# A change to a kernel

A Trainium2 kernel in Tile. Each change is traced through the code before it is run; then its result is given, and at the end why.

## The inputs

From the reference program:

~~~python
D_MODEL = 1024
BATCH = 1
SEQ = 128
DEPTH = 1
DEC_BATCH = 1
DEC_SEQ = 512
PAST_LEN = 256
GRID_W = 64
ML_HEADS = 4
ML_HEAD_DIM = D_MODEL // ML_HEADS
ML_WIDTH = ML_HEADS * ML_HEAD_DIM
DA_HEADS = 8
DA_HEAD_DIM = D_MODEL // (2 * DA_HEADS)
DA_V_DIM = 2 * DA_HEAD_DIM
DA_QK_WIDTH = 2 * DA_HEADS * DA_HEAD_DIM
DA_WIDTH = DA_HEADS * DA_V_DIM
D_FF = 2816
N_MOD = 9
N_GATE_COLS = 4 * ML_HEADS
CHUNK = 128
Q_BLOCK = 128
ROPE_BASE = 10000.0
EPS = 1e-6
IN_SIZES = (ML_WIDTH, ML_WIDTH, ML_WIDTH, ML_WIDTH, N_GATE_COLS,
            DA_QK_WIDTH, DA_QK_WIDTH, DA_WIDTH, D_MODEL, D_MODEL)
D_IN = 4 * ML_WIDTH + N_GATE_COLS + 2 * DA_QK_WIDTH + DA_WIDTH + 2 * D_MODEL
kernel_name = 'diffusion_hybrid_mlstm_diffattn_step'
~~~

The reference program's inputs, by name, type and shape:

~~~text
x_prompt: float32 [1, 128, 1024]
x_sample: float32 [1, 512, 1024]
c: float32 [1, 1024]
cache_k: float32 [1, 1, 256, 8, 2, 64]
cache_v: float32 [1, 1, 256, 8, 128]
state_C: float32 [1, 1, 2, 4, 256, 256]
state_n: float32 [1, 1, 2, 4, 256]
state_m: float32 [1, 1, 2, 4]
c_ctx: float32 [1024]
w_ada: float32 [1, 1024, 9216]
b_ada: float32 [1, 9216]
g_norm: float32 [1, 3, 1024]
ffn1_w1: float32 [1, 1024, 2816]
ffn1_w3: float32 [1, 1024, 2816]
ffn1_w2: float32 [1, 2816, 1024]
ffn2_w1: float32 [1, 1024, 2816]
ffn2_w3: float32 [1, 1024, 2816]
ffn2_w2: float32 [1, 2816, 1024]
w_in: float32 [1, 1024, 9232]
b_gate: float32 [1, 16]
g_qn: float32 [1, 64]
g_kn: float32 [1, 64]
lam_q1: float32 [1, 64]
lam_k1: float32 [1, 64]
lam_q2: float32 [1, 64]
lam_k2: float32 [1, 64]
g_sub: float32 [1, 128]
g_mh: float32 [1, 4, 256]
w_br_m: float32 [1, 1024, 1024]
w_br_d: float32 [1, 1024, 1024]
w_out: float32 [1, 1024, 1024]
~~~

## The kernel

This version passes the check below. Parts that the changes do not touch are left out, as marked.

~~~python
from contextlib import ExitStack
import concourse.bass as bass
import concourse.tile as tile
from concourse import mybir
from concourse._compat import with_exitstack
F32 = mybir.dt.float32
F32R = mybir.dt.float32r
AF = mybir.ActivationFunctionType
ALU = mybir.AluOpType
AX = mybir.AxisListType
PSUM = bass.MemoryType.PSUM
DRAM = bass.MemoryType.DRAM
D = 1024
F = 2816
NS = 512
NP = 128
T = NS + NP
HALF = T // 2
KT = D // 128
FB = F // 256
EPS = 1e-6
LAM_INIT = 0.8 - 0.6
SEGS = (((0, HALF, 0),), ((HALF, NS, 0), (NS, T, 1)))
NEG = -1.0e30
@with_exitstack
def tile_trunk(ctx: ExitStack, tc: tile.TileContext, a: dict):
    nc = tc.nc
    act = nc.scalar.activation
    vec = nc.vector
    pool_e = nc.gpsimd
    def tt(eng, out, in0, in1, op):
        eng.tensor_tensor(out=out, in0=in0, in1=in1, op=op)
    def stt(out, in0, scalar, in1, op0, op1):
        vec.scalar_tensor_tensor(out=out, in0=in0, scalar=scalar, in1=in1, op0=op0, op1=op1)
    def ts(out, in0, s1, op0, s2=None, op1=None):
        if s2 is None:
            vec.tensor_scalar(out=out, in0=in0, scalar1=s1, scalar2=None, op0=op0)
# ... lines 38 to 44 stand in the diff
    hp = ctx.enter_context(tc.tile_pool(name="hh", bufs=1))
    dp = ctx.enter_context(tc.tile_pool(name="scratch", bufs=1, space=DRAM))
    def load(pool, shape, src, **kw):
        t = pool.tile(shape, F32, **kw)
        nc.sync.dma_start(out=t, in_=src)
        return t
    cT = load(cp, [128, KT, 2], a["cT"], name="cT")
    sel = load(cp, [128, 2], a["sel"], name="sel")
    b_ada = load(cp, [128, 72], a["b_ada"], name="b_ada")
    g_norm = load(cp, [128, 3, KT], a["g_norm"], name="g_norm")
    ones = cp.tile([128, 128], F32, name="ones")
    vec.memset(ones, 1.0)
    ident = cp.tile([128, 128], F32, name="ident")
    identr = cp.tile([128, 128], F32R, name="identr")
    mod = cp.tile([128, 72, 2], F32, name="mod")
    scale = cp.tile([128, 3, KT, 2], F32, name="scale")
    half_m = cp.tile([128, 2, KT, 2], F32, name="half_m")
    def m_of(j):
        return mod[:, j * KT : (j + 1) * KT, :]
# ... lines 64 to 69 stand in the diff
        raw = load_raw(src)
        act(h, raw, AF.Copy)
        tt(l_eng or pool_e, lo, raw, h.bitcast(F32), ALU.subtract)
        return h, lo
    def split_w(src, pool=None, tag="w", l_eng=None):
        p = pool or wp
        h = p.tile([128, 2048], F32R, tag=tag + "H", name="wH")
        lo = p.tile([128, 2048], F32R, tag=tag + "L", name="wL")
        return split_into(h, lo, src, l_eng)
    def mm3(ps, lh, ll, rh, rl, first, last):
        nc.tensor.matmul(ps, lh, rh, start=first, stop=False)
        nc.tensor.matmul(ps, lh, rl, start=False, stop=False)
        nc.tensor.matmul(ps, ll, rh, start=False, stop=last)
    def newton_rsqrt(y, v, tmp):
# ... lines 84 to 112 stand in the diff
        for s0, s1, j in SEGS[hf]:
            t = tmp.tile([128, HALF], F32, tag="nt", name="nt", bufs=2)
            tv = t[:, : s1 - s0]
# ... lines 116 to 187 stand in the diff
                    p = psum.tile([128, 512], F32, tag="mm", name="ps_y")
                    p = p[:, :HALF]
                    for f in range(2):
# ... lines 191 to 198 stand in the diff
        fp = ph.enter_context(tc.tile_pool(name="ffn1", bufs=1))
        psum = ph.enter_context(tc.tile_pool(name="ps1", bufs=8, space=PSUM))
        x_all = xp.tile([128, KT, T], F32, name="x")
        for hf in range(2):
            nc.sync.dma_start(out=x_all[:, :, half(hf)], in_=a["x"][:, :, half(hf)])
        x = [x_all[:, d, :] for d in range(KT)]
        cpad = fp.tile([128, KT, 32], F32, name="cpad")
# ... lines 206 to 212 stand in the diff
                fp.tile([128, 2048], F32R, tag="w3H", name="w3H", bufs=2),
                fp.tile([128, 2048], F32R, tag="w3L", name="w3L", bufs=2),
# ... lines 215 to 222 stand in the diff
            t = ada_tags[k]
            raw = load(fp, [128, 2048], a["w_ada_k"][k], tag=t, name="raw_a", bufs=2 if t[:2] == "w3" else 1)
            ps = psum.tile([128, 512], F32, tag="mm", name="ps_a")
            for kk in range(KT):
                q = 32 * (kk % 4)
                nc.tensor.matmul(
# ... lines 229 to 235 stand in the diff
                nc.tensor.matmul(ps2[:, 2 * i : 2 * i + 2], mrow[:, i * 128 : (i + 1) * 128], sel, start=True, stop=True)
                ts(mod[:, ct, :], ps2[:, 2 * i : 2 * i + 2], b_ada[:, ct : ct + 1], ALU.add)
            scale_of(0, 1, k, k + 1)
            for hf in range(2):
                norm_apply(x, 0, 0, hf, k, rs[hf], *hh, fp)
        csil = fp.tile([128, 2, D], F32, name="csil")
        junk = fp.tile([128, D], F32, name="junk")
        def mod_tile(gi):
            raw = load_raw(a["w_ada_c"][gi])
            for i in range(2):
                ct = 16 + 2 * gi + i
                for v in range(2):
                    vec.tensor_tensor_reduce(
                        out=junk, in0=raw[:, i * D : (i + 1) * D], in1=csil[:, v, :], op0=ALU.mult, op1=ALU.add,
# ... lines 250 to 256 stand in the diff
                vec.tensor_copy(identr, ident)
                act(csil, csil, AF.Silu)
# ... lines 259 to 279 stand in the diff
        p = psum.tile([128, 512], F32, tag="mm", name="ps_t")
        p = p[:, :256]
        tok = slice(i * 128, (i + 1) * 128)
        for k in range(KT):
            mm3(p, hH[:, k, tok], hL[:, k, tok], wh[:, k * 256 : (k + 1) * 256], wl[:, k * 256 : (k + 1) * 256], k == 0, k == KT - 1)
        evac(p, i)
    def feat_unit(psum, w, mt, hf, evac, z=None):
        wh, wl = w
        zH, zL = z or (hH, hL)
        cs = half(hf)
        p = psum.tile([128, 512], F32, tag="mm", name="ps_p")
        p = p[:, :HALF]
        for k in range(KT):
            col = k * 256 + mt * 128
            mm3(p, wh[:, col : col + 128], wl[:, col : col + 128], zH[:, k, cs], zL[:, k, cs], k == 0, k == KT - 1)
        evac(p, mt, hf)
# ... lines 296 to 301 stand in the diff
            if i < len(self.q) and self.q[i][2] is None:
                self.q[i][2] = split_w(self.q[i][0])
        def one(self):
            g = self.q[0]
            self.prefetch(0)
            self.prefetch(1)
            cost, f = g[1].pop(0)
            f(g[2])
            if not g[1]:
# ... lines 311 to 318 stand in the diff
                i += 1
# ... lines 320 to 326 stand in the diff
    def tok_units(psum, evac):
        return [(2.6, lambda w, i=i: tok_unit(psum, w, i, evac)) for i in range(5)]
    def feat_units(psum, evac, z=None):
        return [
            (3.3, lambda w, mt=mt, hf=hf: feat_unit(psum, w, mt, hf, evac, z)) for mt in range(2) for hf in range(2)
        ]
    aT_dram = dp.tile([128, KT, T], F32, name="aT_dram")
    zT_dram = dp.tile([128, KT, T], F32, name="zT_dram")
    v_dram = dp.tile([4, 128, 5, 256], F32, name="v_dram")
    o_dram = dp.tile([128, KT, T], F32, name="o_dram")
    gm_dram = dp.tile([128, KT, T], F32, name="gm_dram")
    gd_dram = dp.tile([128, KT, T], F32, name="gd_dram")
    nm_dram = dp.tile([64, T], F32, name="nm_dram")
# ... lines 340 to 346 left out
    psum = att.enter_context(tc.tile_pool(name="ps2", bufs=5, space=PSUM))
    ps_s = att.enter_context(tc.tile_pool(name="ps2s", bufs=1, space=PSUM))
    fill = Fill()
    def gate_rows(gt):
        raw = load(gt, [128, KT, 128], a["w_g"], name="wg_raw")
        wgH = gt.tile([128, KT, 128], F32R, name="wgH")
        wgL = gt.tile([128, KT, 128], F32R, name="wgL")
        act(wgH, raw, AF.Copy)
        tt(pool_e, wgL, raw, wgH.bitcast(F32), ALU.subtract)
        b_g = load(gt, [128, 1], a["b_gate"], name="b_g")
        m0 = load(gt, [64, 1], a["state_m"], name="m0")
        def row(name):
            return gt.tile([64, T], F32, name=name)
        fg, ig = row("fg"), row("ig")
        for hf in range(2):
            cs = half(hf)
            p = psum.tile([128, 512], F32, tag="mm", name="ps_g")
            p = p[:, :HALF]
            for k in range(KT):
                mm3(p, wgH[:, k, :], wgL[:, k, :], hH[:, k, cs], hL[:, k, cs], k == 0, k == KT - 1)
            act(fg[:, cs], p[0:64], AF.Identity, bias=b_g[0:64])
            act(ig[:, cs], p[64:128], AF.Identity, bias=b_g[64:128])
# ... lines 369 to 371 left out
        act(e, e, AF.Ln, bias=1.0)
        stt(lf, fg, 0.0, e, ALU.min, ALU.subtract)
# ... lines 374 to 377 left out
        vec.tensor_tensor_scan(out=b[0:4], data0=keep[0:4], data1=lf[0:4], initial=0.0, op0=ALU.mult, op1=ALU.add)
        vec.tensor_tensor_scan(out=b[32:36, ::-1], data0=keep[32:36, ::-1], data1=lf[32:36, ::-1], initial=0.0, op0=ALU.mult, op1=ALU.add)
        tt(vec, u, ig, b, ALU.subtract)
# ... lines 381 to 385 left out
        for d0, fl in ((0, False), (32, True)):
            r = slice(d0, d0 + 4)
            for c0, c1, init in ((0, 512, m0[r, 0:1]), (512, 640, 0.0)):
                def v(t):
                    w = t[r, c0:c1]
                    return w[:, ::-1] if fl else w
                vec.tensor_tensor_scan(out=v(M), data0=v(A), data1=v(u), initial=init, op0=ALU.add, op1=ALU.max)
# ... lines 393 to 396 left out
        tt(vec, mn, Ml, bl, ALU.add)
# ... lines 398 to 404 left out
        tt(vec, dc, MP, Ml, ALU.subtract)
# ... lines 406 to 409 left out
        ts(nM, M, -1.0, ALU.mult)
        nc.sync.dma_start(out=nm_dram, in_=nM)
        QA = gt.tile([128, T], F32, name="QA")
        QB = gt.tile([128, T], F32, name="QB")
# ... lines 414 to 416 left out
        tt(vec, r3(e), r3(u), Ml[:, :, None].to_broadcast([64, 5, 128]), ALU.subtract)
        act(QA[64:128], e, AF.Exp)
        tt(vec, r3(ig), r3(nM), MP[:, :, None].to_broadcast([64, 5, 128]), ALU.add)
        act(QB[0:64], ig, AF.Exp)
        tt(vec, b, nM, b, ALU.subtract)
# ... lines 422 to 424 left out
    def gate_cols(QA, QB):
        for i in range(5):
            p = psum.tile([128, 512], F32, tag="mm", name="ps_c")
            for j, Q in enumerate((QA, QB)):
# ... lines 429 to 460 left out
    def qk_norm_rope(raw, tab):
        A, B, g = tab
        sq = ap.tile([128, 5, 256], F32, tag="pk", name="sq", bufs=2)
        act(sq, raw, AF.Square)
        ss = ap.tile([128, 20], F32, tag="ss", name="ss", bufs=2)
        vec.tensor_reduce(out=ss, in_=sq.rearrange("p t (g d) -> p (t g) d", d=64), axis=AX.X, op=ALU.add)
        rs = rstd_of(ap, ss, 1.0 / 64, [128, 20], "qk")
# ... lines 468 to 483 left out
    def project_q(pr):
        q_tok[pr] = t = ap.tile([128, 5, 256], F32, tag="qtok", name="q_tok")
        def evac(p, i):
            act(t[:, i, :], p, AF.Copy)
            if i == 4:
                qk_norm_rope(t, tabs[0])
        return a["w_dq"][pr], tok_units(psum, evac)
    def project_k(pr):
        k_tok[pr] = t = ap.tile([128, 5, 256], F32, tag="ktok", name="k_tok")
        def evac(p, i):
            act(t[:, i, :], p, AF.Copy)
            if i == 4:
                qk_norm_rope(t, tabs[1])
                nc.sync.dma_start(out=a["new_k"][:, pr * 256 : (pr + 1) * 256], in_=t[:, 4, :])
        return a["w_dk"][pr], tok_units(psum, evac)
    def project_v(pr):
        v_tok[pr] = t = ap.tile([128, 7, 256], F32, tag="vtok", name="v_tok")
        nc.sync.dma_start(out=t[:, 4:6, :], in_=a["cache_v"][:, :, pr * 256 : (pr + 1) * 256])
        def evac(p, i):
            act(t[:, i if i < 4 else 6, :], p, AF.Copy)
            if i == 4:
                nc.sync.dma_start(out=a["new_v"][:, pr * 256 : (pr + 1) * 256], in_=t[:, 6, :])
        return a["w_dv"][pr], tok_units(psum, evac)
    class Head:
        def __init__(self, hd):
            self.hd = hd
            self.pr, self.h = divmod(hd, 2)
            self.s = {}
        def pack(self):
            hs = slice(self.h * 128, (self.h + 1) * 128)
            qv = q_tok[self.pr][:, :, hs].rearrange("p t (c d) -> p t c d", c=2)
            kv = k_tok[self.pr][:, :, hs].rearrange("p t (c d) -> p t c d", c=2)
            qpk = ap.tile([128, 5, 4, 64], F32R, tag="pk", name="qpk", bufs=2)
            act(qpk[:, :, 0::3, :], qv, AF.Copy)
            tt(vec, qpk[:, :, 1:3, :], qv, qpk[:, :, 0::3, :].bitcast(F32), ALU.subtract)
            self.qT = ap.tile([128, 2, T], F32R, tag="qT", name="qT")
            self.kH = ap.tile([128, 2, 896], F32R, tag="kH", name="kH")
            self.kL = ap.tile([128, 2, 896], F32R, tag="kL", name="kL")
            def transposes(pk, dst, cols_of, ev):
                for i0, n in ((0, 2), (2, 2), (4, 1)):
                    p = psum.tile([128, 2, 2, 128], F32R, tag="mm", name="ps_qkT")
# ... lines 525 to 529 left out
            def ev_a(o, i):
                act(o, i, AF.Copy)
# ... lines 532 to 536 left out
            for i in range(2):
                act(kpk[:, :, i::2, :], kv, AF.Copy)
            for i in range(2):
                tt(vec, kp2[:, :, i::2, :], kv, kpk[:, :, i::2, :].bitcast(F32), ALU.subtract)
            def kt(pk, dst, ev):
                for i0, n in ((0, 2), (2, 2), (4, 1)):
                    p = psum.tile([128, 2, 2, 128], F32R, tag="mm", name="ps_qkT")
# ... lines 544 to 551 left out
            act(self.kH[:, :, 512:768], ck, AF.Copy)
            tt(pool_e, self.kL[:, :, 512:768], ck, self.kH[:, :, 512:768].bitcast(F32), ALU.subtract)
            self.ao = ap.tile([128, 5, 128], F32, tag="ao", name="ao")
        def scores(self, qi):
            s = ps_s.tile([128, 1536], F32, tag="sc", name="sc")
            qs = slice(qi * 128, (qi + 1) * 128)
# ... lines 558 to 576 left out
            ts(nm, mx, -0.125, ALU.mult)
            p0 = ap.tile([128, 768], F32, tag="p0", name="p0", bufs=2)
            p1 = ap.tile([128, 768], F32, tag="p1", name="p1")
            for c, p in enumerate((p0, p1)):
                act(p[:, :w], sv[:, c, :], AF.Exp, bias=nm[:, c : c + 1], scale=0.125, accum_out=sm[:, c : c + 1])
            vec.reciprocal(rc, sm)
            stt(r, sm[:, 0:1], nlam, rc[:, 1:2], ALU.mult, ALU.mult)
            stt(p0[:, :w], p1[:, :w], r, p0[:, :w], ALU.mult, ALU.add)
            self.s[qi] = (p0, rc)
        def turn(self, qi):
# ... lines 587 to 589 left out
            for k0 in range(0, nk, 4):
                n = min(4, nk - k0)
                p = psum.tile([128, 4, 128], F32, tag="mm", name="ps_wT")
                for k in range(n):
                    nc.tensor.transpose(p[:, k, :], p0[:, (k0 + k) * 128 : (k0 + k + 1) * 128], ident)
                if k0 == 0:
                    act(wT[:, :n, :], p[:, :n, :], AF.Copy)
# ... lines 597 to 599 left out
        def values(self, qi):
            wT, rc = self.s.pop(qi)
            nk = 6 if qi < 4 else 1
            p = psum.tile([128, 512], F32, tag="mm", name="ps_o")
            p = p[:, :128]
            for k in range(nk):
                kk = k if qi < 4 else 6
                nc.tensor.matmul(p, wT[:, k, :], v_tok[self.pr][:, kk, self.h * 128 : (self.h + 1) * 128], start=k == 0, stop=k == nk - 1)
            ts(self.ao[:, qi, :], p, rc[:, 0:1], ALU.mult)
        def finish_norm(self):
            ao = self.ao
            sq = ap.tile([128, 5, 128], F32, tag="asq", name="asq")
            act(sq, ao, AF.Square)
            ss = ap.tile([128, 5], F32, tag="ass", name="ass")
            vec.tensor_reduce(out=ss, in_=sq, axis=AX.X, op=ALU.add)
            rs = rstd_of(ap, ss, 1.0 / 128, [128, 5], "ao")
            tt(vec, ao, ao, rs[:, :, None].to_broadcast([128, 5, 128]), ALU.mult)
        def finish(self):
            aT = ap.tile([128, T], F32, tag="asq", name="aT")
            for i0, n in ((0, 4), (4, 1)):
                p = psum.tile([128, 4, 128], F32, tag="mm", name="ps_aT")
                for i in range(n):
# ... lines 622 to 636 stand in the diff
    mqT, mkT = pairs("q", "mqT"), pairs("k", "mkT")
    def q_evac(h):
        return lambda p, mt, hf: act(mqT[h][:, mt, half(hf)], p, AF.Copy, scale=0.0625)
    def k_evac(h):
        return lambda p, mt, hf: vec.tensor_copy(mkT[h][:, mt, half(hf)], p)
    def v_evac(h):
        def f(p, i):
            t = ap.tile([128, HALF], F32, tag="stage", name="stage", bufs=2)
            act(t[:, 0:256], p, AF.Copy)
            nc.sync.dma_start(out=v_dram[h][:, i, :], in_=t[:, 0:256])
        return f
    def o_evac(h):
        def f(p, mt, hf):
            t = ap.tile([128, HALF], F32, tag="stage", name="stage", bufs=2)
            act(t, p, AF.Exp, scale=-1.0)
            nc.sync.dma_start(out=o_dram[:, 2 * h + mt, half(hf)], in_=t)
        return f
    heads = [Head(hd) for hd in range(8)]
    seq = [(h, qi) for h in range(8) for qi in range(5)]
    for n, (h, qi) in enumerate(seq):
        H = heads[h]
        if qi == 0:
            pr, hh_ = divmod(h, 2)
            if hh_ == 0:
                fill.granule(a["w_mq"][pr], feat_units(psum, q_evac(pr)))
                fill.granule(a["w_mk"][pr], feat_units(psum, k_evac(pr)))
                fill.granule(a["w_mv"][pr], tok_units(psum, v_evac(pr)))
            H.pack()
            if hh_ == 1:
                if pr < 3:
                    fill.granule(*project_q(pr + 1))
                    fill.granule(*project_k(pr + 1))
                fill.granule(a["w_mo"][pr], feat_units(psum, o_evac(pr)))
            fill.run(6.0)
        H.scores(qi)
        if n > 0:
            hp_, qp = seq[n - 1]
            P = heads[hp_]
            P.turn(qp)
            fill.run(3.0)
            P.values(qp)
            if qp == 4:
                P.finish_norm()
                if hp_ % 2 == 1:
                    fill.run_through(project_v(hp_ // 2 + 1))
                else:
                    fill.run(3.0)
                P.finish()
        fill.run(4.0 if qi < 4 else 1.0)
    P = heads[7]
    P.turn(4)
    fill.run(3.0)
    P.values(4)
    P.finish_norm()
    fill.drain()
# ... lines 692 to 694 left out
    mp = ml.enter_context(tc.tile_pool(name="ml", bufs=1))
    psum = ml.enter_context(tc.tile_pool(name="ps3", bufs=8, space=PSUM))
    mask = load(mp, [128, 2, 128], a["mask"], name="mask")
    def gate_evac(dst, g):
        def f(p, mt, hf):
            t = mp.tile([128, HALF], F32, tag="stage", name="stage", bufs=3)
            act(t, p, AF.Copy)
            nc.sync.dma_start(out=dst[:, 2 * g + mt, half(hf)], in_=t)
        return f
    for g in range(4):
        fill.granule(a["w_gm"][g], feat_units(psum, gate_evac(gm_dram, g)))
        fill.granule(a["w_gd"][g], feat_units(psum, gate_evac(gd_dram, g)))
    class Memory:
        def __init__(self, h):
            self.h = h
        def load(self):
# ... lines 711 to 716 left out
            for d in range(2):
# ... lines 718 to 720 left out
                tt(pool_e, self.P[:, :, d, :], self.P[:, :, d, :], mask[:, d, None, :].to_broadcast([128, 5, 128]), ALU.add)
# ... lines 722 to 725 left out
        def prep(self, i):
            h = self.h
            q, k = mqT[h], mkT[h]
            tok = slice(i * 128, (i + 1) * 128)
            p = psum.tile([128, 512], F32, tag="mm", name="ps_k")
            for dt in range(2):
                nc.tensor.transpose(p[:, dt * 128 : (dt + 1) * 128], k[:, dt, tok], ident)
            act(self.ktok[:, i, :], p[:, 0:256], AF.Copy)
            p = psum.tile([128, 512], F32, tag="mm", name="ps_st")
# ... lines 735 to 737 left out
            for d in range(2):
                act(self.P[:, i, d, :], self.P[:, i, d, :], AF.Exp, bias=cols[:, i, 0, 4 * d + h : 4 * d + h + 1])
            tt(vec, self.P[:, i], p[:, None, :].to_broadcast([128, 2, 128]), self.P[:, i], ALU.mult)
        def cell(self, i, d, accumulate, inter, update):
# ... lines 742 to 744 left out
            p1 = psum.tile([128, 512], F32, tag="mm", name="ps_n1")
            p1 = p1[:, :258]
            nc.tensor.matmul(p1, self.P[:, i, d, :], va[:, i, :], start=True, stop=True)
            tok = slice(i * 128, (i + 1) * 128)
            num = p1
            if inter:
                p2 = psum.tile([128, 512], F32, tag="mm", name="ps_n2")
# ... lines 752 to 755 left out
                act(num, p2, AF.Copy, scale=cols[:, i, 2, hd : hd + 1])
                tt(vec, num, p1, num, ALU.add)
            if update:
                wv_ = mp.tile([128, 258], F32, tag="wv", name="wv", bufs=2)
                act(wv_, va[:, i, :], AF.Copy, scale=cols[:, i, 1, hd : hd + 1])
# ... lines 761 to 764 left out
                for dt in range(2):
                    p3 = psum.tile([128, 512], F32, tag="mm", name="ps_u")
                    p3 = p3[:, :258]
                    nc.tensor.matmul(p3, self.ktok[:, i, dt * 128 : (dt + 1) * 128], wv_, start=True, stop=True)
                    if inter:
                        stt(new[:, dt, :], C[:, dt, :], decay[:, 32 * d + h, i : i + 1], p3, ALU.mult, ALU.add)
                    else:
                        act(new[:, dt, :], p3, AF.Copy)
# ... lines 773 to 784 left out
        def stats(self):
# ... lines 786 to 790 left out
            ss = mp.tile([128, 5], F32, tag="hss", name="hss")
# ... lines 792 to 795 left out
        def finish(self, i):
            hs, so = self.hs, self.so
            stt(hs[:, i, :], hs[:, i, :], self.rs[:, i : i + 1], self.g, ALU.mult, ALU.mult)
            p = psum.tile([128, 512], F32, tag="mm", name="ps_hT")
            for dt in range(2):
                nc.tensor.transpose(p[:, dt * 128 : (dt + 1) * 128], hs[:, i, dt * 128 : (dt + 1) * 128], ident)
            tok = slice(i * 128, (i + 1) * 128)
            tt(vec, so[:, :, tok], p[:, 0:256].rearrange("p (a b) -> p a b", a=2), so[:, :, tok], ALU.mult)
# ... lines 804 to 808 left out
    for i in range(5):
        mem[0].prep(i)
        fill.run(1.0)
    for h in range(4):
# ... lines 813 to 821 left out
        for j, st in enumerate(steps):
            if st[0] == 4 and st[1] == 0 and h < 3:
                mem[h + 1].load_c()
            m.cell(*st)
            if later:
                later.pop(0)()
            fill.run(2.0)
        for f in later:
            f()
        m.stats()
    fill.drain()
    y1 = pairs("q", "y1")
    x_pairs = pairs("k", "x")
    x = [x_pairs[d // 2][:, d % 2, :] for d in range(KT)]
    def operand(pool, src, tiles):
        zH, zL = tiles
        for d in range(KT):
            t = pool.tile([128, T], F32, tag="zst", name="zst", bufs=3)
            nc.sync.dma_start(out=t, in_=src[:, d, :])
            act(zH[:, d, :], t, AF.Copy)
            tt(vec if d % 2 else pool_e, zL[:, d, :], t, zH[:, d, :].bitcast(F32), ALU.subtract)
    def gate_of(pool, src, g, mt, hf):
        t = pool.tile([128, HALF], F32, tag="stage", name="sig", bufs=3)
        nc.sync.dma_start(out=t, in_=src[:, 2 * g + mt, half(hf)])
        act(t, t, AF.Sigmoid)
        return t
    def d_evac(pool, g):
        def f(p, mt, hf):
            t = gate_of(pool, gd_dram, g, mt, hf)
            tt(vec, y1[g][:, mt, half(hf)], p, t, ALU.mult)
        return f
    aHL = hh_tiles(hp)
    operand(mp, aT_dram, aHL)
    fill.granule(a["w_brd"][0], feat_units(psum, d_evac(mp, 0), aHL))
    for i in range(5):
        fill.run(3.0)
        mem[3].finish(i)
    fill.drain()
    ml.close()
    mix.close()
    psum = ctx.enter_context(tc.tile_pool(name="ps4", bufs=8, space=PSUM))
    zp = ctx.enter_context(tc.tile_pool(name="zz", bufs=1))
    with tc.tile_pool(name="gate", bufs=1) as gp:
        for g in range(1, 4):
            fill.granule(a["w_brd"][g], feat_units(psum, d_evac(gp, g), aHL))
        fill.run(13.0)
        zHL = hh_tiles(zp)
        operand(gp, zT_dram, zHL)
        fill.run(30.0)
        yH, yL = hh_tiles(hp)
        def m_evac(g):
            def f(p, mt, hf):
                cs = half(hf)
                t = gate_of(gp, gm_dram, g, mt, hf)
                tt(vec, t, p, t, ALU.mult)
                tt(vec, t, t, y1[g][:, mt, cs], ALU.add)
                d = 2 * g + mt
                act(yH[:, d, cs], t, AF.Copy)
                tt(pool_e, yL[:, d, cs], t, yH[:, d, cs].bitcast(F32), ALU.subtract)
            return f
        for g in range(4):
            fill.granule(a["w_brm"][g], feat_units(psum, m_evac(g), zHL))
        for g in range(4):
            nc.sync.dma_start(out=x_pairs[g], in_=x_dram[:, 2 * g : 2 * g + 2, :])
        fill.drain()
    with tc.tile_pool(name="ffn2", bufs=1) as fp:
        class Halves:
            def __init__(self, lo, hi):
                self.t = (lo, hi)
# ... lines 891 to 894 left out
        W = [split_w(a["w_out"][g]) for g in range(2)]
        W.append(split_w(a["w_out"][2], fp, "w2"))
        raw = load_raw(a["w_out"][3])
        t = [qk_pool.tile([128, 1024], F32R, tag=f"q{i}", name="wo") for i in range(4)]
        for i in range(2):
            r = raw[:, i * 1024 : (i + 1) * 1024]
            act(t[i], r, AF.Copy)
            tt(pool_e, t[2 + i], r, t[i].bitcast(F32), ALU.subtract)
        W.append((Halves(t[0], t[1]), Halves(t[2], t[3])))
# ... lines 904 to 915 stand in the diff
        def g_tiles2():
            return (
# ... lines 918 to 927 stand in the diff
}
def lay_out(inputs):
    import numpy as np
    i = {k: np.asarray(v) for k, v in inputs.items()}
    f32 = np.float32
    o = {}
    def cols(w):
        return w.reshape(8, 128, w.shape[1] // 256, 256).transpose(2, 1, 0, 3)
    def rows(w):
        return w.reshape(w.shape[0] // 256, 2, 128, 1024).transpose(0, 2, 1, 3)
    x = np.concatenate([i["x_sample"][0], i["x_prompt"][0]], 0)
    o["x"] = x.T.reshape(8, 128, 640).transpose(1, 0, 2)
# ... lines 940 to 948 left out
    o["b_ada"] = i["b_ada"][0].reshape(72, 128).T
# ... lines 950 to 952 left out
    o["w_ada_c"] = wa[:, 2048:].T.reshape(28, 2, 128, 1024).transpose(0, 2, 1, 3)
    for s, n in (("a", "ffn1"), ("b", "ffn2")):
        o["w1" + s] = cols(i[n + "_w1"][0])
        o["w3" + s] = cols(i[n + "_w3"][0])
        o["w2" + s] = rows(i[n + "_w2"][0])
    w = i["w_in"][0]
    at = 0
    for n, width in (("mq", 1024), ("mk", 1024), ("mv", 1024), ("mo", 1024), ("g", 16), ("dq", 1024), ("dk", 1024), ("dv", 1024), ("gm", 1024), ("gd", 1024)):
        s = w[:, at : at + width]
        at += width
        if n != "g":
            o["w_" + n] = cols(s)
            continue
# ... lines 966 to 1007 left out
    s, t = np.arange(128)[:, None], np.arange(128)[None, :]
    mask[:, 0][s > t] = NEG
    mask[:, 1][s < t] = NEG
    o["mask"] = mask
    return {k: np.ascontiguousarray(v) for k, v in o.items()}
def build(nc, shapes):
    a = {}
    for n, s in shapes.items():
# ... lines 1016 to 1022 stand in the diff
    c = r["new_c"].transpose(0, 1, 3, 2, 4).reshape(1, 1, 2, 4, 256, 258)
    return (
        y[512:].reshape(1, 128, 1024).copy(), y[:512].reshape(1, 512, 1024).copy(),
        r["new_k"].reshape(1, 1, 128, 8, 2, 64), r["new_v"].reshape(1, 1, 128, 8, 128),
        c[..., :256].copy(), c[..., 256].copy(), r["new_m"].reshape(1, 1, 2, 4),
    )
def kernel(**inputs):
    import concourse.bacc as _bacc
# ... lines 1031 to 1033 left out
    build(nc, {k: v.shape for k, v in o.items()})
    r = _run(nc, [{"in_" + k: v for k, v in o.items()}], core_ids=[0])
    return unpack({n: r.results[0]["out_" + n] for n in _OUTS})
~~~

## The check

Each version is built for the chip and then run in the instruction-level simulator with its race detector on. The run must end, and the outputs must be finite and agree with the reference within bounds. A version can fail by a data race, a semaphore race, a deadlock, NaN or inf, wrong values, a read of memory that it has not written, or a refusal by the build. The simulator fills memory that was never written with NaN and refuses most reads of bytes that still belong to an earlier tile. Tile gives a tile its slot at its first write; tiles of one tag take their slots in the order in which the code first writes them, while other ready work may be reordered; a deadlock over slots is found when the kernel is built. The race detector takes semaphore waits and drains, with what follows from them, as order. Queue order serves between TensorE's matmuls and transposes, except in the row-tile case below; on another engine it does not order a compute instruction's write after an earlier compute instruction's read, whatever the distance. It also counts as data races, when nothing orders them, two engines on one PSUM bank and 32-partition quadrant, reads included; two matmuls from different row tiles of one tiling mode into one bank and quadrant; and two Pool instructions in which different Q7 cores both read or both write the same 16 partitions, the cores being counted from each operand's start partition. A wait on an engine's compute instruction covers its earlier compute instructions. Most reads of SBUF or PSUM bytes last written under another tensor's name are refused, padding included.

## Change 1, to the kernel above

~~~diff
--- before.py
+++ after.py
@@ -38,7 +38,7 @@
         else:
             vec.tensor_scalar(out=out, in0=in0, scalar1=s1, scalar2=s2, op0=op0, op1=op1)
     def natural_log_exp():
-        nc.scalar.preload_act_table_set("natural_log_exp_and_others")
+        tc.keep_in_program_order(nc.scalar.preload_act_table_set("natural_log_exp_and_others"))
     cp = ctx.enter_context(tc.tile_pool(name="const", bufs=1))
     rawp = ctx.enter_context(tc.tile_pool(name="raw", bufs=2))
     wp = ctx.enter_context(tc.tile_pool(name="wring", bufs=2))
@@ -64,6 +64,8 @@
     def scale_of(n, j, d0=0, d1=KT):
         for v in range(2):
             stt(scale[:, n, d0:d1, v], m_of(j)[:, d0:d1, v], 1.0, g_norm[:, n, d0:d1], ALU.add, ALU.mult)
+    def half(hf):
+        return slice(hf * HALF, (hf + 1) * HALF)
     def load_raw(src):
         return load(rawp, [128, 2048], src, tag="raw", name="raw")
     def split_into(h, lo, src, l_eng=None):
@@ -84,29 +86,31 @@
         stt(tmp, y, -0.5, y, ALU.mult, ALU.mult)
         tt(vec, tmp, tmp, v, ALU.mult)
         stt(y, tmp, 1.5, y, ALU.add, ALU.mult)
-    def rstd_of(pool, ss, inv_n, shape, tag, bufs=1):
+    def rstd_of(pool, ss, inv_n, shape, tag, bufs=1, ybufs=1):
         v = pool.tile(shape, F32, tag=tag + "v", name="rv", bufs=bufs)
-        y = pool.tile(shape, F32, tag=tag + "y", name="ry", bufs=bufs)
+        y = pool.tile(shape, F32, tag=tag + "y", name="ry", bufs=max(bufs, ybufs))
         t = pool.tile(shape, F32, tag=tag + "t", name="rt", bufs=bufs)
         ts(v, ss, inv_n, ALU.mult, EPS, ALU.add)
         act(t, v, AF.Ln)
         act(y, t, AF.Exp, scale=-0.5)
         newton_rsqrt(y, v, t)
         return y
-    def norm_stats(x, hf, tmp, psum):
-        c0 = hf * HALF
-        acc = tmp.tile([128, HALF], F32, tag="nacc", name="nacc", bufs=1)
-        for d in range(KT):
-            xs = x[d][:, c0 : c0 + HALF]
+    class Stats:
+        def __init__(self, x, hf, tmp, psum):
+            self.x, self.hf, self.tmp, self.psum = x, hf, tmp, psum
+            self.acc = tmp.tile([128, HALF], F32, tag="nacc", name="nacc", bufs=2)
+        def add(self, d):
+            xs = self.x[d][:, half(self.hf)]
             if d == 0:
-                act(acc, xs, AF.Square)
-            else:
-                sq = tmp.tile([128, HALF], F32, tag="nsq", name="nsq", bufs=2)
-                act(sq, xs, AF.Square)
-                tt(vec, acc, acc, sq, ALU.add)
-        ps = psum.tile([128, 512], F32, tag="mm", name="ps_ss")
-        nc.tensor.matmul(ps[:, :HALF], ones, acc, start=True, stop=True)
-        return rstd_of(tmp, ps[:, :HALF], 1.0 / D, [128, HALF], f"n{hf}")
+                act(self.acc, xs, AF.Square)
+                return
+            sq = self.tmp.tile([128, HALF], F32, tag="nsq", name="nsq", bufs=2)
+            act(sq, xs, AF.Square)
+            tt(vec, self.acc, self.acc, sq, ALU.add)
+        def rstd(self):
+            ps = self.psum.tile([128, 512], F32, tag="mm", name="ps_ss")
+            nc.tensor.matmul(ps[:, :HALF], ones, self.acc, start=True, stop=True)
+            return rstd_of(self.tmp, ps[:, :HALF], 1.0 / D, [128, HALF], "nr", ybufs=2)
     def norm_apply(x, n, m_shift, hf, d, rs, hH, hL, tmp):
         c0 = hf * HALF
         shift = m_of(m_shift)
@@ -116,72 +120,41 @@
             stt(tv, x[d][:, s0:s1], scale[:, n, d, j : j + 1], rs[:, s0 - c0 : s1 - c0], ALU.mult, ALU.mult)
             sh = shift[:, d, j : j + 1]
             act(hH[:, d, s0:s1], tv, AF.Identity, bias=sh)
-            stt(hL[:, d, s0:s1], tv, sh, hH[:, d, s0:s1].bitcast(F32), ALU.add, ALU.subtract)
+            if d % 2 == 0:
+                stt(hL[:, d, s0:s1], tv, sh, hH[:, d, s0:s1].bitcast(F32), ALU.add, ALU.subtract)
+            else:
+                act(tv, tv, AF.Identity, bias=sh)
+                tt(pool_e, hL[:, d, s0:s1], tv, hH[:, d, s0:s1].bitcast(F32), ALU.subtract)
     def hh_tiles(pool):
         return (
             pool.tile([128, KT, T], F32R, tag="hH", name="hH"),
             pool.tile([128, KT, T], F32R, tag="hL", name="hL"),
         )
-    def norm_half(x, n, m_shift, hf, hh, tmp, psum):
-        rs = norm_stats(x, hf, tmp, psum)
-        for d in range(KT):
-            norm_apply(x, n, m_shift, hf, d, rs, *hh, tmp)
     def add_residual(x, ps, d, hf, gate):
         c0 = hf * HALF
         for s0, s1, j in SEGS[hf]:
             stt(x[d][:, s0:s1], ps[:, s0 - c0 : s1 - c0], gate[:, d, j : j + 1], x[d][:, s0:s1], ALU.mult, ALU.add)
-    def half(hf):
-        return slice(hf * HALF, (hf + 1) * HALF)
-    def ffn(x, hh, w1, w3, w2, gate, fp, psum, w3_tiles, g_tiles, before=None, first_block=None, last_half=None):
+    def ffn(x, hh, w1, w3, w2, gate, fp, psum, w3_tiles, g_tiles, between=None, first_block=None, last=None):
         hH, hL = hh
+        units = [(f, hf) for hf in range(2) for f in range(2)]
         def weights(b):
             return split_w(w1[b]), split_into(*w3_tiles(b), w3[b])
-        nxt = weights(0)
-        for b in range(FB):
-            W1, W3 = nxt
-            W2 = None if b == 0 and first_block is not None else split_w(w2[b], fp, "w2")
-            gH, gL = g_tiles()
-            units = [(f, hf) for f in range(2) for hf in range(2)]
-            def glu(f, hf, ps):
-                cs = half(hf)
-                g = fp.tile([128, HALF], F32, tag="g", name="g", bufs=2)
-                act(g, ps[0], AF.Silu)
-                tt(vec, g, ps[1], g, ALU.mult)
-                act(gH[:, f, cs], g, AF.Copy)
-                tt(vec, gL[:, f, cs], g, gH[:, f, cs].bitcast(F32), ALU.subtract)
-            def acc_tiles():
-                r = []
-                for i in range(2):
-                    p = psum.tile([128, 512], F32, tag="mm", name="ps_f")
-                    r.append(p[:, :HALF])
-                return r
-            def step(ps, f, hf, k):
-                cs = half(hf)
-                col = k * 256 + f * 128
-                for p, (wh, wl) in zip(ps, (W1, W3)):
-                    mm3(p, wh[:, col : col + 128], wl[:, col : col + 128], hH[:, k, cs], hL[:, k, cs], k == 0, k == KT - 1)
-            if b == 0 and first_block is not None:
-                ps = [acc_tiles() for _ in units[:3]]
-                for k in range(KT):
-                    first_block(k)
-                    for (f, hf), p in zip(units, ps):
-                        step(p, f, hf, k)
-                for (f, hf), p in zip(units, ps):
-                    glu(f, hf, p)
-                units = units[3:]
-                W2 = split_w(w2[b], fp, "w2")
-            for f, hf in units:
-                ps = acc_tiles()
-                for i in range(2):
-                    wh, wl = (W1, W3)[i]
-                    for k in range(KT):
-                        col = k * 256 + f * 128
-                        mm3(ps[i], wh[:, col : col + 128], wl[:, col : col + 128], hH[:, k, half(hf)], hL[:, k, half(hf)], k == 0, k == KT - 1)
-                glu(f, hf, ps)
-            if b + 1 < FB:
-                nxt = weights(b + 1)
-            if before is not None:
-                before(b)
+        def acc_tiles():
+            return [psum.tile([128, 512], F32, tag="mm", name="ps_f")[:, :HALF] for _ in range(2)]
+        def up(p, w, f, hf, k):
+            col = k * 256 + f * 128
+            cs = half(hf)
+            mm3(p, w[0][:, col : col + 128], w[1][:, col : col + 128], hH[:, k, cs], hL[:, k, cs], k == 0, k == KT - 1)
+        def glu(g2, f, hf, ps):
+            gH, gL = g2
+            cs = half(hf)
+            g = fp.tile([128, HALF], F32, tag="g", name="g", bufs=2)
+            act(g, ps[0], AF.Silu)
+            tt(vec, g, ps[1], g, ALU.mult)
+            act(gH[:, f, cs], g, AF.Copy)
+            tt(vec, gL[:, f, cs], g, gH[:, f, cs].bitcast(F32), ALU.subtract)
+        def down(b, g2, W2):
+            gH, gL = g2
             for hf in range(2):
                 cs = half(hf)
                 for d in range(KT):
@@ -191,8 +164,48 @@
                         col = f * D + d * 128
                         mm3(p, W2[0][:, col : col + 128], W2[1][:, col : col + 128], gH[:, f, cs], gL[:, f, cs], f == 0, f == 1)
                     add_residual(x, p, d, hf, gate)
+                    if b == FB - 1:
+                        last.final(d, hf)
                 if b == FB - 1:
-                    last_half(hf)
+                    last.half(hf)
+        nxt = weights(0)
+        held = None
+        for b in range(FB):
+            W = nxt
+            g2 = g_tiles()
+            todo = units
+            if b == 0 and first_block is not None:
+                todo = units[3:]
+                ps = [acc_tiles() for _ in units[:3]]
+                for k in range(KT):
+                    first_block(k)
+                    for (f, hf), p in zip(units, ps):
+                        for i in range(2):
+                            up(p[i], W[i], f, hf, k)
+                for (f, hf), p in zip(units, ps):
+                    glu(g2, f, hf, p)
+            for n, (f, hf) in enumerate(todo):
+                ps = acc_tiles()
+                for i in range(2):
+                    for k in range(KT):
+                        up(ps[i], W[i], f, hf, k)
+                glu(g2, f, hf, ps)
+                if between is not None:
+                    between(b, n)
+                if n == 0 and b + 1 < FB:
+                    nxt = weights(b + 1)
+            if b == 0 and first_block is not None:
+                held = (b, g2, split_w(w2[b], fp, "w2"))
+                continue
+            if held is None:
+                down(b, g2, split_w(w2[b], fp, "w2"))
+            elif b < FB - 1:
+                down(*held)
+                held = (b, g2, split_w(w2[b], fp, "w2"))
+            else:
+                W2 = split_w(w2[b])
+                down(*held)
+                down(b, g2, W2)
     x_dram = dp.tile([128, KT, T], F32, name="x_dram")
     with ExitStack() as ph:
         xp = ph.enter_context(tc.tile_pool(name="x1", bufs=1))
@@ -206,7 +219,12 @@
         vec.memset(cpad, 0.0)
         act(cpad[:, :, 0:2], cT, AF.Silu)
         natural_log_exp()
-        rs = [norm_stats(x, hf, fp, psum) for hf in range(2)]
+        rs = []
+        for hf in range(2):
+            st = Stats(x, hf, fp, psum)
+            for d in range(KT):
+                st.add(d)
+            rs.append(st.rstd())
         hh = hh_tiles(hp)
         def w3_tiles(b):
             return (
@@ -215,8 +233,8 @@
             )
         def g_tiles():
             return (
-                fp.tile([128, 2, T], F32R, tag="gH", name="gH"),
-                fp.tile([128, 2, T], F32R, tag="gL", name="gL"),
+                fp.tile([128, 2, T], F32R, tag="gH", name="gH", bufs=2),
+                fp.tile([128, 2, T], F32R, tag="gL", name="gL", bufs=2),
             )
         ada_tags = ("w2H", "w2L", "w3H", "w3L") * 2
         def first_block(k):
@@ -229,7 +247,7 @@
                     ps[q : q + 32, :256], cpad[:, kk, :], raw[:, kk * 256 : (kk + 1) * 256],
                     start=kk < 4, stop=kk >= 4, tile_position=(0, q),
                 )
-            mrow = fp.tile([128, 256], F32, tag="mrow", name="mrow", bufs=2)
+            mrow = fp.tile([128, 256], F32, tag="mrow", name="mrow")
             vec.tensor_copy(mrow, ps[:, :256])
             ps2 = psum.tile([128, 512], F32, tag="mm", name="ps_at")
             for i, ct in enumerate((KT + k, k)):
@@ -250,7 +268,7 @@
                         scale=1.0, scalar=0.0, accum_out=mod[:, ct, v : v + 1],
                     )
                 ts(mod[:, ct, :], mod[:, ct, :], b_ada[:, ct : ct + 1], ALU.add)
-        def mod_block(b):
+        def mod_block(b, n):
             if b == 0:
                 nc.sync.dma_start(out=csil, in_=a["c_rows"].partition_broadcast(128))
                 nc.sync.dma_start(out=ident, in_=a["ident"])
@@ -259,21 +277,30 @@
                 for gi in range(4):
                     mod_tile(gi)
                 ts(half_m[:, 0], m_of(2), 0.5, ALU.mult)
-            elif b <= 8:
-                for gi in range(3 * b + 1, 3 * b + 4):
-                    mod_tile(gi)
-            if b == 8:
+                return
+            i = 4 * (b - 1) + n
+            if i < 24:
+                mod_tile(4 + i)
+            if i == 23:
                 scale_of(1, 4)
                 scale_of(2, 7)
                 ts(half_m[:, 1], m_of(8), 0.5, ALU.mult)
         hh2 = []
-        def last_half(hf):
-            if hf == 0:
-                natural_log_exp()
-                hh2.extend(hh_tiles(hp))
-            norm_half(x, 1, 3, hf, hh2, fp, psum)
-            nc.sync.dma_start(out=x_dram[:, :, half(hf)], in_=x_all[:, :, half(hf)])
-        ffn(x, hh, a["w1a"], a["w3a"], a["w2a"], half_m[:, 0], fp, psum, w3_tiles, g_tiles, mod_block, first_block, last_half)
+        stats = []
+        class ToMixing:
+            def final(self, d, hf):
+                if d == 0:
+                    stats.append(Stats(x, hf, fp, psum))
+                stats[hf].add(d)
+            def half(self, hf):
+                if hf == 0:
+                    natural_log_exp()
+                    hh2.extend(hh_tiles(hp))
+                rs = stats[hf].rstd()
+                for d in range(KT):
+                    norm_apply(x, 1, 3, hf, d, rs, *hh2, fp)
+                nc.sync.dma_start(out=x_dram[:, :, half(hf)], in_=x_all[:, :, half(hf)])
+        ffn(x, hh, a["w1a"], a["w3a"], a["w2a"], half_m[:, 0], fp, psum, w3_tiles, g_tiles, mod_block, first_block, ToMixing())
     hH, hL = hh2
     def tok_unit(psum, w, i, evac):
         wh, wl = w
@@ -296,6 +323,7 @@
     class Fill:
         def __init__(self):
             self.q = []
+            self.due = 0.0
         def granule(self, src, units):
             self.q.append([src, list(units), None])
         def prefetch(self, i):
@@ -311,8 +339,9 @@
                 self.q.pop(0)
             return cost
         def run(self, us):
-            while us > 0 and self.q:
-                us -= self.one()
+            self.due += us
+            while self.due > 0 and self.q:
+                self.due -= self.one()
         def run_through(self, granule):
             i = 0
             while i < len(self.q) and self.q[i][2] is not None:
@@ -320,7 +349,7 @@
             g = [granule[0], list(granule[1]), None]
             self.q.insert(i, g)
             while g[1]:
-                self.one()
+                self.due -= self.one()
         def drain(self):
             while self.q:
                 self.one()
@@ -622,15 +651,17 @@
                     nc.tensor.transpose(p[:, i, :], self.ao[:, i0 + i, :], ident)
                 act(aT[:, i0 * 128 : (i0 + n) * 128], p.rearrange("p a b -> p (a b)")[:, : n * 128], AF.Copy, scale=gs)
             nc.sync.dma_start(out=aT_dram[:, self.hd, :], in_=aT)
-    for p in (project_q, project_k, project_v):
-        fill.granule(*p(0))
+    (src_q, u_q), (src_k, u_k) = project_q(0), project_k(0)
+    w_q, w_k = split_w(src_q), split_w(src_k)
+    for w, units in ((w_q, u_q[:2]), (w_k, u_k[:2]), (w_q, u_q[2:]), (w_k, u_k[2:])):
+        for _, f in units:
+            f(w)
     with tc.tile_pool(name="gates", bufs=1) as gt:
+        fill.granule(*project_v(0))
         fill.prefetch(0)
-        fill.run(2 * 2.6)
         Q = gate_rows(gt)
-        fill.run(20.0)
+        fill.drain()
         gate_cols(*Q)
-        fill.drain()
     qk_pool = ctx.enter_context(tc.tile_pool(name="mlqk", bufs=1, side="right"))
     def pairs(tag, name):
         return [qk_pool.tile([128, 2, T], F32, tag=f"{tag}{i}", name=name) for i in range(4)]
@@ -904,12 +935,19 @@
         m5 = m_of(5)
         hh = hh_tiles(zp)
         for hf in range(2):
+            st = Stats(x, hf, fp, psum)
+            def evac(p, mt, hf):
+                d = 2 * g + mt
+                add_residual(x, p, d, hf, m5)
+                st.add(d)
             for g in range(4):
                 for mt in range(2):
-                    feat_unit(psum, W[g], mt, hf, lambda p, mt, hf: add_residual(x, p, 2 * g + mt, hf, m5), (yH, yL))
+                    feat_unit(psum, W[g], mt, hf, evac, (yH, yL))
             if hf == 0:
                 natural_log_exp()
-            norm_half(x, 2, 6, hf, hh, fp, psum)
+            rs = st.rstd()
+            for d in range(KT):
+                norm_apply(x, 2, 6, hf, d, rs, *hh, fp)
         def w3_tiles2(b):
             t = hp.tile([128, 2, 2048], F32R, tag=("hH", "hL")[b % 2], name="w3")
             return t[:, 0], t[:, 1]
@@ -918,10 +956,12 @@
                 qk_pool.tile([128, 2, T], F32R, tag="q0", name="gH"),
                 qk_pool.tile([128, 2, T], F32R, tag="q1", name="gL"),
             )
-        def store(hf):
-            for d in range(KT):
+        class Store:
+            def final(self, d, hf):
                 nc.sync.dma_start(out=a["y"][:, d, half(hf)], in_=x[d][:, half(hf)])
-        ffn(x, hh, a["w1b"], a["w3b"], a["w2b"], half_m[:, 1], fp, psum, w3_tiles2, g_tiles2, last_half=store)
+            def half(self, hf):
+                pass
+        ffn(x, hh, a["w1b"], a["w3b"], a["w2b"], half_m[:, 1], fp, psum, w3_tiles2, g_tiles2, last=Store())
 _OUTS = {
     "y": (128, 8, 640), "new_k": (128, 1024), "new_v": (128, 1024),
     "new_c": (2, 4, 128, 2, 258), "new_m": (2, 4, 1),
@@ -1016,7 +1056,7 @@
         a[n] = nc.dram_tensor("in_" + n, s, F32, kind="ExternalInput").ap()
     for n, s in _OUTS.items():
         a[n] = nc.dram_tensor("out_" + n, s, F32, kind="ExternalOutput").ap()
-    with tile.TileContext(nc) as tc:
+    with tile.TileContext(nc, schedule_with_timeline_sim=True) as tc:
         tile_trunk(tc, a)
 def unpack(r):
     y = r["y"].transpose(2, 1, 0).reshape(640, 1024)
~~~

### Trace

1. The hunks, in order.
 - The table preload is wrapped in `keep_in_program_order`.
 - `half` moves up.
 - `rstd_of` gains `ybufs`. `Stats` replaces `norm_stats` (tag `nacc` bufs 2, tags `nrv/nry/nrt`).
 - `norm_apply` sends odd `d` through ACT and Pool.
 - `ffn` is reordered: units by half, next weights after unit 0, `down` delayed by a block, last W2 in `wring`.
 - ffn1 gets `gH/gL` bufs 2 and `mrow` bufs 1.
 - `mod_block(b, n)` handles one `mod_tile` per unit; `ToMixing` collects statistics.
 - `Fill` gets a running balance `due`, charged in `run` and in `run_through`.
 - q and k of pair 0 are projected directly; v(0) drains between gate rows and columns.
 - The output projection feeds `Stats`; `Store` writes y per `d`; the build uses the timeline scheduler.

2. SBUF in ffn1.
 - const: 64+32+288+96+512+512+512+576+192+128 = 2912. raw 16384, wring 32768, hh 40960, x 20480. Subtotal 113504.
 - ffn1: cpad 1024, w3 32768, w2 16384, g 2560, gH/gL 20480, nacc 2560, nsq 2560, nr 5120, nt 2560, mrow 1024, csil 8192, junk 4096 = 99328.
 - The total is 212832 against about 208 KiB. It fits on the printed tiles, with about nothing to spare.

3. Does the delayed `down` starve a slot?
 - b=0 holds g(0) and W2(0) in the single w2 slot.
 - b=1 takes the second g slot, and `weights(2)` takes the slots of W1(0)/W3(0), whose reads are already issued. `down(*held)` then reads W2(0) before `split_w(w2[1], fp, "w2")` writes.
 - A middle block, b=5, does the same with g(4) and g(5).
 - At b=10, `W2 = split_w(w2[b])` takes the wring slot of W1(9), since no further weights are requested. Closed.
 - In ffn2 `held` stays None and g has one buffer. `down(b)` precedes the next `glu`, and W3 alternates hH/hL. Closed.

4. PSUM in `first_block`: three units hold 6 banks, and `ps_a` and `ps_at` take the other 2 of 8. Both rstd results stay live in `nry` with two slots. Closed.

5. Modulation indices: b=0 has one remaining unit, so `mod_block(0, 0)` runs once and covers gi 0..3, columns 16..23, which `half_m[:, 0]` needs. For b=1..6 and n=0..3, `i` runs 0..23 and gi 4..27. At i=23 every column up to 71 is written before `scale_of`. Closed.

6. `norm_apply`, odd d: ACT writes hH from tv, then rewrites tv in place, and Pool reads tv and hH. All operands are in SBUF, which Pool may reach, and start at partition 0, so each core keeps its own partitions. Tile orders the engines. Closed.

7. Does `ToMixing.half` overwrite live hH? All `up` matmuls of b=10 precede `down(10)`, so the new tiles wait only on issued reads. Inside the methods `half(hf)` resolves to the enclosing function, not to the method. Closed.

8. Pair 0: `w_q` and `w_k` fill the two wring slots. All ten units run before `fill.prefetch(0)` needs a slot. `fill.drain()` completes v(0). The balance is 0 on entering the head loop.

9. The balance decides which projections are issued before `H.pack()`. Costs: mq 13.2, mk 13.2, mv 13.0, q 13.0, k 13.0, mo 13.2, v 13.0.
 - Head 0: runs add 6+4, then 3·(3+4), then 3+1 = 35.
 - Head 1: 6+3+3+4+21+4 = 41. The total is 76.
 - Queue work: 39.4 + q(1) 13 + k(1) 13 = 65.4, so pair 1 is ready. With mo(0) the work is 78.6 and `due` = -2.6.

10. Pair 1.
 - Head 2, qi 0: +6 gives 3.4, two mq units give -3.2, and +3 gives -0.2.
 - `run_through(project_v(1))`: mq and mk are prefetched, so v goes in at index 2. The work is 6.6+13.2+13 = 32.8, now charged by `self.due -= self.one()`, so `due` = -33.0.
 - The rest of head 2 adds 4+21+4 = 29, giving -4.0 and no units.
 - Head 3 appends q(2), k(2), mo(1) behind mv and adds 41, giving 37.0 of budget. mv+q+k = 39; the fifth k unit starts because 36.4 < 37.0. Pair 2 is just complete, `due` = -2.0.

11. Pair 2.
 - Head 4, qi 0: the queue is mo(1), mq, mk, mv. +6 gives 4.0, two mo units give -2.6. +3 gives 0.4, one more gives -2.9.
 - `run_through(project_v(2))`: mo and mq are prefetched. The work is 3.3+13.2+13 = 29.5, so `due` = -32.4.
 - The rest of head 4 adds 29, giving -3.4. mk and mv are untouched.
 - Head 5 appends q(3), k(3), mo(2) and adds 41, giving 37.6 of budget. mk+mv = 26.2; the fifth q unit starts at 36.6 and ends at 39.2. `due` = -1.6, and no unit of k(3) has run.

12. Cross-check by totals. The budget through head 5 is 76+79+79 = 234. The work before the first k(3) unit is 78.6+91.6+39.4+13+13 = 235.6. Since 234 < 235.6, k(3) is absent whatever the rounding.

13. Does anything force k(3) before head 6? At h=6, qi=0 the code appends mq, mk, mv and calls `H.pack()` before `fill.run(6.0)`. `pack` takes `kv = k_tok[self.pr]...` with pr=3, and `act(kpk[:, :, i::2, :], kv, AF.Copy)` reads it. `k_tok[3]` was bound when `project_k(3)` was called, but its only writers are `evac` (`act(t[:, i, :], p, AF.Copy)`) and the `qk_norm_rope` that follows. None has been issued. The loop and `Fill` are printed, and neither contains another guard. The old `run` forgave overshoot and `run_through` was free, so this shortage is new.

14. Remaining places. In the output projection, `evac` reads the current `g` and `st` at once; closed. `Store.final` issues each y piece after its residual; closed.

15. Weighing. The unwritten read of `k_tok[3]` is certain on every schedule, because it is fixed by the order in which the code writes its instructions. No earlier fault was found; the SBUF sum of step 2 is another tight point. A tile read before its first write has no slot of its own, so the builder might report it in another form. The forecast is a read of memory never written, at head 6's pack.

Verdict before the run: it reads memory that it has not written, or goes out of bounds (chance of passing: 4 in 100).

### Result

The version read memory that it had not written, or went out of bounds.

~~~text
RuntimeError: Attempt to read data for sbuf tensor k_tok_9103 (id: 757) accessed memory that's potentially conflicting with
  - k_tok_7707 (line 521, id: 607)
~~~

## Trying a fix

Steps 11 to 13 found it: `k_tok_9103` (id 757) is pair 3's unwritten tile. The bytes head 6's pack reads still belong to `k_tok_7707` (line 521, id 607), pair 2's tile. A repair must finish k before each new pair's pack, charging `due`.

~~~diff
--- before.py
+++ after.py
@@ -327,4 +327,8 @@
         def granule(self, src, units):
             self.q.append([src, list(units), None])
+            return self.q[-1]
+        def finish(self, g):
+            while g[1]:
+                self.due -= self.one()
         def prefetch(self, i):
             if i < len(self.q) and self.q[i][2] is None:
@@ -690,4 +694,6 @@
             pr, hh_ = divmod(h, 2)
             if hh_ == 0:
+                if pr > 0:
+                    fill.finish(next_k)
                 fill.granule(a["w_mq"][pr], feat_units(psum, q_evac(pr)))
                 fill.granule(a["w_mk"][pr], feat_units(psum, k_evac(pr)))
@@ -697,5 +703,5 @@
                 if pr < 3:
                     fill.granule(*project_q(pr + 1))
-                    fill.granule(*project_k(pr + 1))
+                    next_k = fill.granule(*project_k(pr + 1))
                 fill.granule(a["w_mo"][pr], feat_units(psum, o_evac(pr)))
             fill.run(6.0)
~~~

The queue is served from the front and q is appended just before k, so finishing k also finishes q ahead of it. By step 11's count the guard runs five units at head 6 and none at heads 2 and 4, leaving `due` at -14.6. At most two weight pairs stay live, and no tile is added. The remaining risk is a fault in the phases after head 6, under the new scheduler or in the second feed-forward, which the stopped run may have hidden. Chance of passing: 80 in 100.

The patched version passed the check.

The pass confirms that finishing k before each later pair's pack closes the fault; it was not run on a chip. The patch cures it and gives up the spreading of five k units at head 6. "must", read over "charging `due`", is too strong: the order alone closes the read. That the older tile is "pair 2's tile" is likely only, since the line that makes `ap` is left out.

## Why change 1 failed

The rule that decides is the check's: most reads of bytes that still belong to an earlier tile are refused, and this one was. Before the change the same `H.pack()` call had no guard either; it was protected only by the old charging, in which each `run` forgot its overshoot and `run_through` cost nothing, so k was issued in time. By the code's order a chip would likely be harmed too: head 6 would pack stale keys, giving wrong values.

The trace in hindsight. Steps 9 to 13 decided it and hold on a recount. The result settles step 15's doubt about the form of the report: it came as a refused read against an older `k_tok`. Step 2's sum recounts to 212832, against about 208 KiB, and the build went through. A deadlock over slots is found when the kernel is built, so that build already bore out step 3's closing for ffn2 as to slots. The failing run gave no evidence on the values of ffn2 or on step 14's closings for the output projection and `Store`, which lie after the stop. The patched version ran through them and passed, so they are borne out there, and no second fault showed. The deciding steps rest on printed lines.

To carry over. When a change alters how a budgeted queue of work is charged, add up grants against costs up to each consumer, and look for a call that forces the producer to be issued before the read.
